# A change to a kernel

A Trainium2 kernel in raw Bass for eight cores. Each change is traced through the code before it is run; then its result is given, and at the end why.

## The inputs

From the reference program:

~~~python
D_MODEL = 1024
BATCH = 1
SEQ = 1024
DEPTH = 1
GRID_W = 64
CTX_LEN = 256
N_MLA_HEADS = 8
MLA_Q_RANK = 256
MLA_KV_RANK = 128
MLA_NOPE_DIM = 64
MLA_ROPE_DIM = 32
MLA_QK_DIM = MLA_NOPE_DIM + MLA_ROPE_DIM
MLA_V_DIM = 64
N_GLA_HEADS = 4
GLA_DK = 64
GLA_DV = 128
GLA_GATE_RANK = 16
GLA_GATE_NORM = 16.0
GLA_CHUNK = 64
D_FF = 2816
MACARON_WEIGHT = 0.5
Q_BLOCK = 128
ROPE_BASE = 10000.0
EPS = 1e-6
N_MOD = 9
D_MLA_OUT = N_MLA_HEADS * MLA_V_DIM
D_GLA_OUT = N_GLA_HEADS * GLA_DV
D_MIX = D_MLA_OUT + D_GLA_OUT
IN_SPLITS = (MLA_Q_RANK, MLA_KV_RANK + MLA_ROPE_DIM, N_GLA_HEADS * GLA_DK, N_GLA_HEADS * GLA_DK,
             D_GLA_OUT, D_GLA_OUT, 2 * GLA_GATE_RANK)
D_IN = 256 + 160 + 256 + 256 + 512 + 512 + 32
kernel_name = "hybrid_mla_gla_macaron_dit_block"
_drawn_inputs = setup_inputs
def setup_inputs(seed: int = 0) -> dict:
    key = jax.random.key(seed)
    ks = jax.random.split(key, 24)
    f32 = jnp.float32
    nrm = lambda k, shape, s: jax.random.normal(k, shape, f32) * s
    L, D = DEPTH, D_MODEL
    return {
        "x": nrm(ks[0], (BATCH, SEQ, D), 1.0),
        "c": nrm(ks[1], (BATCH, D), 1.0),
        "ctx": nrm(ks[2], (BATCH, CTX_LEN, D), 1.0),
        "c_ctx": nrm(ks[3], (D,), 1.0),
        "w_ada": nrm(ks[4], (L, D, N_MOD * D), 0.5 * D ** -0.5),
        "b_ada": nrm(ks[5], (L, N_MOD * D), 0.02),
        "norm_pre": 1.0 + nrm(ks[6], (L, 3, D), 0.05),
        "norm_post": 1.0 + nrm(ks[7], (L, 3, D), 0.05),
        "ffn1_w_in": nrm(ks[8], (L, D, 2 * D_FF), D ** -0.5),
        "ffn1_w_out": nrm(ks[9], (L, D_FF, D), D_FF ** -0.5),
        "ffn2_w_in": nrm(ks[10], (L, D, 2 * D_FF), D ** -0.5),
        "ffn2_w_out": nrm(ks[11], (L, D_FF, D), D_FF ** -0.5),
        "w_in": nrm(ks[12], (L, D, D_IN), D ** -0.5),
        "mla_q_norm": 1.0 + nrm(ks[13], (L, MLA_Q_RANK), 0.05),
        "mla_w_qb": nrm(ks[14], (L, MLA_Q_RANK, N_MLA_HEADS * MLA_QK_DIM), MLA_Q_RANK ** -0.5),
        "mla_kv_norm": 1.0 + nrm(ks[15], (L, MLA_KV_RANK), 0.05),
        "mla_w_kvb": nrm(ks[16], (L, MLA_KV_RANK, N_MLA_HEADS * (MLA_NOPE_DIM + MLA_V_DIM)), MLA_KV_RANK ** -0.5),
        "gla_w_a_fwd": nrm(ks[17], (L, GLA_GATE_RANK, N_GLA_HEADS * GLA_DK), GLA_GATE_RANK ** -0.5),
        "gla_b_a_fwd": nrm(ks[18], (L, N_GLA_HEADS * GLA_DK), 0.1),
        "gla_w_a_bwd": nrm(ks[19], (L, GLA_GATE_RANK, N_GLA_HEADS * GLA_DK), GLA_GATE_RANK ** -0.5),
        "gla_b_a_bwd": nrm(ks[20], (L, N_GLA_HEADS * GLA_DK), 0.1),
        "gla_norm": 1.0 + nrm(ks[21], (L, GLA_DV), 0.05),
        "w_out": nrm(ks[22], (L, D_MIX, D), D_MIX ** -0.5),
    }
def setup_inputs(seed=0):
    import zlib
    import numpy as np
    out = dict(_drawn_inputs(seed))
    spreads = {}
    factors = {'norm_post': 2.913,
     'mla_q_norm': 8.0,
     'mla_kv_norm': 8.0,
     'gla_b_a_fwd': 6.474,
     'gla_b_a_bwd': 6.363,
     'gla_norm': 20.797}
    for name, (base, spread) in spreads.items():
        noise = np.random.default_rng([zlib.crc32(name.encode()), seed]).standard_normal(out[name].shape)
        drawn = base * np.exp(spread * noise) if base else spread * noise
        out[name] = __import__('jax').numpy.asarray(drawn.astype(out[name].dtype))
    for name, factor in factors.items():
        out[name] = (out[name] * factor).astype(out[name].dtype)
    return out
~~~

## The kernel

This version passes the check below. Parts that the changes do not touch are left out, as marked.

~~~python
from contextlib import ExitStack
import numpy as np
import concourse.bass as bass
from concourse import mybir
CORES = 8
P = 128
D = 1024
DK = D // P
LAT = 1024
CTX = 256
TOK = LAT + CTX
FF = 2816
FJ = FF // P
HEADS, NOPE, ROPE, VD = 8, 64, 32, 64
# ... lines 15 to 18 left out
GRID_W = 64
EPS = 1e-6
GATE_NORM = 16.0
BANK = 512
# ... lines 23 to 35 left out
GROUPS = FF // 256
# ... lines 37 to 40 left out
def flat(ap):
    return ap.rearrange("p a b -> p (a b)")
def build(nc, x_t, cond, cond_cols, w_shift, w_ada, b_ada, pre, post, f1_in, f1_out, f2_in, f2_out, w_ks, w_tm, w_ow,
          rope_wa, consts_d, mask_d, gnorm_d, w_qb, w_kvb, w_out, out):
    with ExitStack() as ctx:
        def sem(name):
            return ctx.enter_context(nc.semaphore(name))
# ... lines 48 to 50 left out
        def put(name, shape, dt, at=None):
            size = int(np.prod(shape[1:])) * (1 if dt == U8 else 4)
            at = plan["at"] if at is None else at
            t = nc.alloc_sbuf_tensor_at(name, list(shape), dt, offset=at)
            plan["at"] = at + -(-size // 32) * 32
            assert plan["at"] <= end, (name, plan["at"] - end)
            return t
        bank = ctx.enter_context(nc.psum_tensor("bank", [P, 8, BANK], F32))
# ... lines 59 to 68 left out
        ident, tri = const_sb[:, 0:P], const_sb[:, P:3 * P].rearrange("p (a b) -> p a b", b=P)
# ... lines 70 to 78 left out
        def kb(n):
            return arena + n * 1024
# ... lines 81 to 121 left out
        h_tok = put("h_tok", [P, D], F32, at=kb(0))
# ... lines 123 to 187 left out
        wkv_hi = put("wkv_hi", [P, 2 * BANK], F32R, at=kb(153))
        wkv_lo = put("wkv_lo", [P, 2 * BANK], F32R)
# ... lines 190 to 193 left out
        wo_raw = put("wo_raw", [P, DK, D], F32, at=kb(40))
        wo_hi = put("wo_hi", [P, 3, D], F32R, at=kb(120))
        wo_lo = put("wo_lo", [P, 3, D], F32R)
        m_hi = put("m_hi", [P, DK, P], F32R, at=kb(27))
        m_lo = put("m_lo", [P, DK, P], F32R)
        rows = put("rows", [P, 3, D], F32, at=kb(177))
# ... lines 200 to 212 stand in the diff
        assert plan["at"] == kb(199)
        link_sem = {n: sem(f"{n}_link") for n in ("dve", "act", "pool")}
        count = {n: 0 for n in link_sem}
        def link(eng, name, ins):
            count[name] += 1
            ins.then_inc(link_sem[name], 1)
            eng.wait_ge(link_sem[name], count[name])
        EXP_LN = "natural_log_exp_and_others"
        consts_in = sem("consts_in")
        CONSTS = 16 * 4
        filled = sem("filled")
        CONST_FILLS = 3
        ada_in = [sem(f"ada_in{i}") for i in range(4)]
        ada_c_in, ada_c_cond_in, ada_c_silu, ada_c_mul, ada_c_sum = (
            sem(f"ada_c_{n}") for n in ("in", "cond_in", "silu", "mul", "sum"))
        cond_in, cond_silu, ada_mul, gains_done = (sem(n) for n in ("cond_in", "cond_silu", "ada_mul", "gains_done"))
        PARTS = (ada_a, ada_b)
        shift_mm, shift_out = sem("shift_mm"), sem("shift_out")
# ... lines 231 to 251 left out
        def shift_scalar(act):
            act.wait_ge(shift_mm, DK)
            act.activation(shift_rows[:, :], flat(bank[0:2, 4:6]), ACT.Copy).then_inc(shift_out, 1)
        def shift_vector(dve):
            dve.wait_ge(shift_mm, DK + 1)
            dve.tensor_tensor(mods[:, 0], bank[:, 3, 0:2 * DK].rearrange("p (k c) -> p k c", c=2), bada_sb[:, 0],
                              ALU.add).then_inc(gains_done, 1)
# ... lines 259 to 265 left out
        def ada_tile(dve, a, t):
# ... lines 267 to 273 left out
            for c in range(a.conds):
# ... lines 275 to 277 left out
                dve.tensor_tensor_reduce(out=a.junk[:, n % 2], in0=a.w[:, t % 4], in1=cond_all[c][:, :], scale=1.0,
                                         scalar=0.0, op0=ALU.mult, op1=ALU.add,
                                         accum_out=mods[:, m, k, c:c + 1]).then_inc(ada_mul, 1)
# ... lines 281 to 323 left out
        def ada_b_pool_mul(pool, n):
# ... lines 325 to 332 left out
            pool.tensor_tensor(ada_b_pool[:, n % 2], ada_b.w[:, 3], cond_all[c][:, :], ALU.mult).then_inc(ada_c_mul, 1)
# ... lines 334 to 342 left out
        def ada_c_pool(pool, n):
# ... lines 344 to 347 left out
            pool.tensor_tensor(ada_c_w[:, :], ada_c_w[:, :], ada_c_cond[:, :], ALU.mult).then_inc(ada_c_mul, 1)
# ... lines 349 to 354 left out
        class Norms:
            def __init__(self, n, room, steps, post_s, pre_s):
                self.room, self.steps, self.post_s, self.pre_s = room, steps, post_s, pre_s
                self.x_in = [sem(f"{n}_x_in{c}") for c in range(len(CHUNKS))]
                if self.posts():
                    self.added = (sem(f"{n}_added_even"), sem(f"{n}_added_odd"))
                self.hi, self.lo, self.squared, self.stat, self.rooted, self.scaled = (
                    sem(f"{n}_{x}") for x in ("hi", "lo", "squared", "stat", "rooted", "scaled"))
# ... lines 363 to 368 left out
        def norm_sum(pe, q, n, k):
# ... lines 370 to 373 left out
            pe.matmul(bank[:, norm_bank(q, n), 0:w], ones[:, :], norm_sq(q, n, k)[:, 0:w], start=(k == 0),
                      stop=(k == DK - 1)).then_inc(q.stat, 1)
# ... lines 376 to 378 left out
        def norm_square(act, q, n, k):
            kind, c = q.steps[n]
# ... lines 381 to 386 left out
            if n * DK + k >= 4 and not (q is n2 and n == 0):
                act.wait_ge(q.stat, n * DK + k - 3)
            act.activation(norm_sq(q, n, k)[:, 0:CHUNKS[c][1]], res[c][:, k], ACT.Square).then_inc(q.squared, 1)
        def norm_root(act, q, n):
            w = CHUNKS[q.steps[n][1]][1]
            act.wait_ge(q.stat, (n + 1) * DK)
# ... lines 393 to 404 left out
        def norm_scale(dve, q, n, k):
            kind, c = q.steps[n]
# ... lines 407 to 414 left out
            dve.scalar_tensor_tensor(out=y if kind == "post" else q.room.tmp[:, k % 2, 0:w], in0=y,
                                     scalar=gain[:, k, which:which + 1], in1=q.room.rstd[:, n % 2, 0:w],
                                     op0=ALU.mult, op1=ALU.mult).then_inc(q.scaled, 1)
        def norm_low(dve, q, n, k):
# ... lines 419 to 421 left out
            dve.scalar_tensor_tensor(out=a_lo[c][:, k], in0=q.room.tmp[:, k % 2, 0:w],
                                     scalar=mods[:, 3 * q.pre_s, k, which:which + 1],
                                     in1=a_hi[c][:, k].bitcast(F32), op0=ALU.add,
                                     op1=ALU.subtract).then_inc(q.lo, 1)
# ... lines 426 to 430 left out
        def pre_vector(dve, q, n, before=lambda k: None):
# ... lines 432 to 438 left out
        def post_vector(dve, q, n, before=lambda k: None):
# ... lines 440 to 473 left out
        def w1_low(dve, j, half, part=None):
# ... lines 475 to 477 left out
            ins = dve.tensor_tensor(w1_lo[:, half, x], w1_raw[:, half, x], w1_hi[:, half, x].bitcast(F32), ALU.subtract)
# ... lines 479 to 563 left out
        def ffn_scalar(act):
# ... lines 565 to 593 left out
            def last_hidden(c):
# ... lines 595 to 599 left out
                act.activation(u_f[:, x], bank[:, c, 0:w], ACT.Silu).then_inc(f_silu, 1)
# ... lines 601 to 608 left out
        def ffn_vector(dve, more):
# ... lines 610 to 613 left out
            def gated(j, half=None):
# ... lines 615 to 618 left out
                ins = dve.tensor_tensor(u_f[:, x], u_f[:, x], gate_value(1)[:, x], ALU.mult)
                if half != 0:
                    ins.then_inc(f_u, 1)
            def u_low(j, half=None):
# ... lines 623 to 625 left out
                ins = dve.tensor_tensor(u_lo[:, u_slot(j), x], u_f[:, x], u_hi[:, u_slot(j), x].bitcast(F32),
# ... lines 627 to 629 left out
            def last_gated(c):
# ... lines 631 to 634 left out
                dve.tensor_tensor(u_f[:, x], u_f[:, x], bank[:, 3 + c, 0:w], ALU.mult).then_inc(f_u, 1)
            def last_low(c):
# ... lines 637 to 639 left out
                dve.tensor_tensor(u_lo[:, u_slot(FJ - 1), x], u_f[:, x], u_hi[:, u_slot(FJ - 1), x].bitcast(F32),
                                  ALU.subtract).then_inc(f_u_lo, 1)
            def add(g, n):
# ... lines 643 to 647 left out
                else:
                    if n == 0:
                        dve.wait_ge(f_y_add, g * Y_STEPS)
                    ins = dve.tensor_tensor(y, y, acc, ALU.add)
# ... lines 652 to 689 left out
            for n in range(1, DK):
                add(PAIRS - 1, n)
# ... lines 692 to 694 left out
            post_vector(dve, n2, 0, before=lambda k: add(PAIRS - 1, DK + k))
            def add_last_chunk(k):
                for n in range(2 * k, min(2 * k + 2, DK)):
                    add(PAIRS - 1, 2 * DK + n)
            pre_vector(dve, n2, 1, before=add_last_chunk)
            for n in range(2, N2_STEPS):
                (post_vector if n2.steps[n][0] == "post" else pre_vector)(dve, n2, n)
        CTX_TILE = LAT // P
        def chunk_of(t):
# ... lines 704 to 709 stand in the diff
            [("gT", 0), ("zo", 0), ("tm", 0), ("kT", 0), ("ld", 0), ("ld", 1), ("tm", 1), ("lv", 0), ("ld", 2), ("G", 0),
             ("tm", 2), ("lv", 1), ("ld", 3), ("tm", 3), ("lv", 2), ("ld", 4)] +
            [("z", 1), ("z", 2), ("lv", 3), ("ld", 5), ("z", 3), ("R", 0), ("tm", 4)] + many("E", 1, 2, 3) +
            [("lv", 4), ("ld", 6), ("tm", 5), ("S", 0), ("z", 4), ("z", 5), ("lv", 5), ("ld", 7), ("tm", 6), ("z", 6),
             ("z", 7), ("lv", 6), ("R", 1), ("lv", 7), ("qd", 0), ("tm", 7)] + many("E", 4, 5, 6, 7) +
            [("kvs", 0), ("kvs", 1), ("tm", 8), ("T", 0), ("S", 1), ("z", 8), ("z", 9), ("kvs", 2), ("qT", 0), ("R", 2),
             ("wq", 0), ("wkv", 0), ("kvn", 0), ("tm", 9), ("rot", 0), ("K", 0), ("q", 0)] + many("E", 8, 9) +
            many("V", 0, 1) + [("s", 0)] + many("V", 2, 3) + [("max", 0), ("exp", 0), ("S", 2)] + many("V", 4, 5) +
# ... lines 718 to 732 stand in the diff
            elif kind == "tm":
                turn(("gv", i), 2 * (i % 2))
                turn(("gk", i), 2 * (i % 2) + 1)
            elif kind == "lv":
                turn(("lv", i, 0), 4)
                turn(("lv", i, 1), 5)
            elif kind in ("z", "E", "S", "T", "kvs", "V", "qT", "pv", "o"):
                turn((kind, i), 6 + six % 2)
                six += 1
            elif kind == "row":
                turn((kind, i, 0), 6)
                turn((kind, i, 1), 7)
        wide, wide_turns = 0, {}
        for kind, i in STEPS:
# ... lines 747 to 749 left out
        bank_full = [sem(f"bank_full{b}") for b in range(8)]
        bank_free = [sem(f"bank_free{b}") for b in range(8)]
        wide_full = [sem(f"wide_full{b}") for b in range(2)]
        wide_free = [sem(f"wide_free{b}") for b in range(2)]
# ... lines 754 to 758 left out
        def full(eng, name):
            b, n = turns[name]
            eng.wait_ge(bank_full[b], n + 1)
            return bank[:, b]
# ... lines 763 to 777 left out
        def wide_done(eng, name):
            g, n = wide_turns[name]
            eng.wait_ge(wide_full[g], n + 1)
            return flat(bank[:, 3 * g:3 * g + 3])
# ... lines 782 to 788 left out
        raw_in = [sem(f"raw_in{i}") for i in range(RAW)]
        TM_IN = 5
        tm_in = [sem(f"tm_in{i}") for i in range(TM_IN)]
        wq_in, wkv_in, mask_in, rope_in, gnorm_in = (sem(f"{n}_in") for n in ("wq", "wkv", "mask", "rope", "gnorm"))
        ow_hi_s, raw_hi, raw_lo, ow_mm, tm_hi_s, tm_lo_s, ga_out, own_ones, own_out, qa_scaled, gate_out = (
            sem(n) for n in ("ow_hi", "raw_hi", "raw_lo", "ow_mm", "tm_hi_s", "tm_lo_s", "ga_out", "own_ones", "own_out",
                             "qa_scaled", "gate_out"))
        zo_sp, zo_cum, lv_dif, lv_exp, lv_mul, diag_mul, qd_exp, qd_mul, z_sp, gla_r, kd_out, o_root = (
            sem(n) for n in ("zo_sp", "zo_cum", "lv_dif", "lv_exp", "lv_mul", "diag_mul", "qd_exp", "qd_mul", "z_sp", "gla_later",
                             "kd_out", "o_root"))
        kv_squared, kvn_out, kvn_hi_s, kvn_lo_s, wq_hi_s, wq_lo_s, wkv_hi_s, wkv_lo_s, qn_hi_s, qn_lo_s = (
            sem(n) for n in ("kv_squared", "kvn_out", "kvn_hi_s", "kvn_lo_s", "wq_hi_s", "wq_lo_s", "wkv_hi_s",
                             "wkv_lo_s", "qn_hi_s", "qn_lo_s"))
        q_raw, q_hi_s, q_lo_s, rot_hi, rot_lo, v_hi_s, k_hi_s, k_lo_s, s_max, p_hi_s, m_hi_s, m_lo_s = (
            sem(n) for n in ("q_raw", "q_hi_s", "q_lo_s", "rot_hi", "rot_lo", "v_hi_s", "k_hi_s", "k_lo_s", "s_max",
# ... lines 804 to 811 stand in the diff
        FFN1_DONE = PAIRS * Y_STEPS
# ... lines 813 to 820 stand in the diff
        wa = rope[0:2 * GRANK + 1, 0:2 * GATES]
        STAT = {"qa": 0, "decay": 8, "o": 16, "max": 24, "bias": 32, "sum": 40, "y": 48, "h": 49, "y2": 50}
        def stat(name, n=0, width=1):
            return stats[:, STAT[name] + n:STAT[name] + n + width]
        def split_of(l):
            if l < KS_LOADS:
# ... lines 827 to 861 left out
        def second_sync(sp):
# ... lines 863 to 884 left out
            sp.dma_start(gnorm_row[:, :], gnorm_d.partition_broadcast(P)).then_inc(gnorm_in, 16)
            full(sp, ("side", 2))
            sp.dma_start(mask_raw[:, :, :], mask_d).then_inc(mask_in, 16)
            sp.dma_start(wq_raw[:, :, :], w_qb).then_inc(wq_in, 16)
            full(sp, ("gk", 7))
            sp.dma_start(wkv_raw[:, :], w_kvb).then_inc(wkv_in, 16)
# ... lines 891 to 900 stand in the diff
            def g2_load(g):
# ... lines 902 to 916 stand in the diff
            def h(i):
                acc = claim(pe, ("h", i))
                pe.wait_ge(n2.rooted, 2)
                for k in range(4):
                    last = pe.transpose(acc[:, k * P:(k + 1) * P], res[0][:, 4 * i + k, 0:P], ident)
                last.then_inc(b_full(("h", i)), 1)
            def kv_or_side(name, c, m):
# ... lines 924 to 927 left out
                x = slice(m * P, (m + 1) * P)
# ... lines 929 to 1063 left out
            def K(pr):
# ... lines 1065 to 1071 left out
                last.then_inc(w_full(("K", pr)), 1)
# ... lines 1073 to 1091 left out
            def pv(h):
# ... lines 1093 to 1102 left out
                last.then_inc(b_full(("pv", h)), 1)
            def row(i):
                pe.wait_ge(gains_done, 4)
                col = (gain_post[:, 1], gain_pre[:, 2], mods[:, 6], gain_post[:, 2])[i]
                for half in range(2):
                    acc = claim(pe, ("row", i, half))
                    for k in range(4):
                        last = pe.matmul(acc[:, k * P:(k + 1) * P],
                                         col[:, 4 * half + k, 0:1].to_broadcast([P, P]), ident, start=True, stop=True)
                    last.then_inc(b_full(("row", i, half)), 1)
            def turned(acc, src):
                for k in range(DK):
                    last = pe.transpose(acc[:, k * P:(k + 1) * P], src[:, k * P:(k + 1) * P], ident)
                return last
            def mT(_):
# ... lines 1118 to 1120 left out
                turned(acc, mix).then_inc(w_full(("mT", 0)), 1)
# ... lines 1122 to 1130 left out
            for kind, i in PROJ + STEPS:
                if (kind, i) == ("side", 0):
                    norm_step(pe, n2, 4)
                if (kind, i) == ("kv", 1):
                    norm_step(pe, n2, 5)
                do.get(kind, skip)(i)
            assert wide % 2 == 0
            pe.wait_ge(wide_free[0], wide // 2)
            y = flat(bank[:, 0:2])
            for k in range(DK):
                pe.wait_ge(wo_lo_s, k + 1)
                pe.wait_ge(m_lo_s, 1)
                for c in range(2):
                    x = slice(c * BANK, (c + 1) * BANK)
# ... lines 1145 to 1162 stand in the diff
            def turn2(g):
                pe.wait_ge(u2_s, g + 1)
                acc = bank[:, 2 + g % 2]
                if g >= 2:
                    pe.wait_ge(u2_lo_s, g - 1)
                for i in range(2):
                    last = pe.transpose(acc[:, i * P:(i + 1) * P], u2[:, g % 2, i * P:(i + 1) * P], ident)
# ... lines 1170 to 1177 stand in the diff
                                      (g2_hi[:, g % 2, i, x], g2_lo[g % G_SLOTS][:, i, x]), g == 0 and i == 0,
                                      g == GROUPS - 1 and i == 1)
                last.then_inc(y2_mm, 1)
            for b in (6, 7):
                pe.wait_ge(bank_free[b], had[b])
            for g in range(GROUPS):
# ... lines 1184 to 1188 left out
            turn2(GROUPS - 1)
            project2(GROUPS - 2)
            project2(GROUPS - 1)
        def second_scalar(act):
            def copy(dst, src):
                return act.activation(dst, src, ACT.Copy)
# ... lines 1195 to 1201 left out
            def h(i):
# ... lines 1203 to 1206 left out
                copy(h_tok[:, i * BANK:(i + 1) * BANK], src).then_inc(b_free(("h", i)), 1)
            def kv(c):
                t0, w, _ = CHUNKS[c]
                src = full(act, ("kv", c))
                copy(kvx[:, t0:t0 + w], src[:, 0:w]).then_inc(b_free(("kv", c)), 1)
            def side_(c):
                t0, w, _ = CHUNKS[c]
                src = full(act, ("side", c))
                copy(side[0:2 * GRANK, t0:t0 + w], src[0:2 * GRANK, 0:w]).then_inc(ga_out, 1)
            def oa(_):
                src = full(act, ("oa", 0))
                copy(own[:, 0:BANK], src).then_inc(own_out, 1)
# ... lines 1219 to 1225 left out
            def ts(k):
# ... lines 1227 to 1229 left out
                copy(tm_hi[:, k], tm_raw[:, k]).then_inc(tm_hi_s, 1)
            def gT(_):
                src = full(act, ("gT", 0))
                copy(flat(gq[:, :, :]), src[:, 0:2 * P]).then_inc(b_free(("gT", 0)), 1)
            def kT(_):
                src = full(act, ("kT", 0))
                copy(flat(gk[:, :, :]), src[:, 0:2 * P]).then_inc(b_free(("kT", 0)), 1)
            def zo_(_):
                src = full(act, ("zo", 0))
                softplus(flat(zo[:, :, :]), src).then_inc(zo_sp, 1)
            def tm(t):
# ... lines 1241 to 1245 left out
                copy(kv_tok(t)[:, GATES:], src).then_inc(b_free(("gv", t)), 1)
                src = full(act, ("gk", t))
                copy(kv_tok(t)[:, 0:GATES], src[:, 0:GATES]).then_inc(b_free(("gk", t)), 1)
# ... lines 1249 to 1253 left out
            def qd(_):
                act.wait_ge(zo_cum, 2)
                act.activation(flat(zo[:, :, :]), flat(cum[:, :, :]), ACT.Exp, scale=1 / GATE_NORM).then_inc(qd_exp, 1)
# ... lines 1257 to 1272 left out
            def kvs(c):
                t0, w, _ = CHUNKS[c]
                if c == 0:
# ... lines 1276 to 1278 left out
                    act.activation(kv_sq[:, :], kvx[:, :], ACT.Square).then_inc(kv_squared, 1)
# ... lines 1280 to 1283 left out
            def wq(_):
                act.wait_ge(wq_in, 16)
                full(act, ("gk", 7))
                copy(wq_hi[:, :, :], wq_raw[:, :, :]).then_inc(wq_hi_s, 1)
            def wkv(_):
# ... lines 1289 to 1292 left out
                copy(wkv_hi[:, :], wkv_raw[:, :]).then_inc(wkv_hi_s, 1)
            def qT(_):
                freed(act, ("qT", 0))
                copy(qn_hi[:, :, :], qn[:, :, :]).then_inc(qn_hi_s, 1)
            def kvn(_):
                act.wait_ge(kvn_out, 1)
                copy(kvn_hi[:, :], kvx[:, :]).then_inc(kvn_hi_s, 1)
            def q(_):
                src = wide_done(act, ("q", 0))[:, 0:HEADS * P]
                copy(flat(q_f[0:NOPE]), src[0:NOPE]).then_inc(q_raw, 1)
                wide_freed(act, ("q", 0))
                copy(q_hi[0:QK], q_f[0:QK]).then_inc(q_hi_s, 1)
            def rot(_):
                for c in range(NCH):
                    freed(act, ("side", c))
                for slot in range(2):
                    copy(k_hi[NOPE:QK, slot], side[NOPE:QK, :]).then_inc(rot_hi, 1)
            def V(t):
                src = full(act, ("V", t))
                copy(v_hi[:, t], src).then_inc(v_hi_s, 1)
            def K(pr):
# ... lines 1314 to 1317 left out
                for hh in range(2):
                    copy(k_hi[0:NOPE, hh], src[hh * NOPE:(hh + 1) * NOPE, 0:TOK]).then_inc(k_hi_s, 1)
            def exp(h):
# ... lines 1321 to 1324 left out
                act.activation(probs[:, h % 2], src, ACT.Exp, scale=SCALE, bias=stat("bias", h),
                               accum_out=stat("sum", h)).then_inc(w_free(("s", h)), 1)
            def t_(h):
# ... lines 1328 to 1330 left out
                copy(p_hi[h % 2][:, :], src).then_inc(p_hi_s, 1)
# ... lines 1332 to 1340 left out
            def row(i):
                if i == 0:
                    freed(act, ("o", 0))
                for half in range(2):
                    src = full(act, ("row", i, half))
                    dst = rows[:, i] if i < 3 else row_last[:, :]
                    copy(dst[:, half * BANK:(half + 1) * BANK], src).then_inc(b_free(("row", i, half)), 1)
            def mT(_):
                src = wide_done(act, ("mT", 0))[:, 0:D]
                copy(flat(m_hi[:, :, :]), src).then_inc(m_hi_s, 1)
            def wo(k):
# ... lines 1352 to 1354 left out
                if k >= 3:
                    act.wait_ge(wo_mm, k - 2)
                copy(wo_hi[:, k % 3], wo_raw[:, k]).then_inc(wo_hi_s, 1)
# ... lines 1358 to 1362 left out
            def own_high(r):
# ... lines 1364 to 1367 left out
                copy(hi, src).then_inc(ow_hi_s, 1)
# ... lines 1369 to 1412 left out
            for kind, i in STEPS:
                do.get(kind, skip)(i)
            for k in range(2, DK):
                wo(k)
            def g1_high(g):
                loaded(act, g1_in, g)
                if g == 1:
# ... lines 1420 to 1426 stand in the diff
                    act.wait_ge(wo_mm, DK)
                if g >= 2:
                    act.wait_ge(y2_mm, g - 1)
                copy(g2_hi[:, g % 2], g2_raw[g % G_SLOTS][:, :, :]).then_inc(g2_hi_s, 1)
# ... lines 1431 to 1448 stand in the diff
                    act.wait_ge(u2_s, g - 1)
                act.activation(gate2[:, g % 2], bank[:, g % 2, 0:2 * P], ACT.Silu).then_inc(gate2_s, 1)
            def u2_high(g):
                act.wait_ge(t2_mm, g + 1)
                if g >= 2:
                    act.wait_ge(y2_mm, g - 1)
# ... lines 1455 to 1470 stand in the diff
                return dve.tensor_tensor(dst, src, hi.bitcast(F32), ALU.subtract)
            def side_(c):
                t0, w, _ = CHUNKS[c]
                src = full(dve, ("side", c))
                dve.wait_ge(ga_out, c + 1)
                r, sine = slice(NOPE, QK), slice(QK, P)
# ... lines 1477 to 1481 left out
                link(dve, "dve", dve.tensor_tensor(dst, src[r, 0:w], rope[r, t0:t0 + w], ALU.mult))
                link(dve, "dve", dve.tensor_tensor(src[r, 0:w], src[sine, 0:w], rope[sine, t0:t0 + w], ALU.mult))
                dve.tensor_tensor(dst, dst, src[r, 0:w], ALU.add).then_inc(b_free(("side", c)), 1)
            def oa(_):
                freed(dve, ("oa", 0))
                dve.tensor_scalar(q_a, q_a, stat("qa"), None, ALU.mult).then_inc(qa_scaled, 1)
            def ts(k):
                dve.wait_ge(tm_hi_s, k + 1)
                minus(tm_lo[:, k], tm_raw[:, k], tm_hi[:, k]).then_inc(tm_lo_s, 1)
            def zo_(_):
# ... lines 1492 to 1494 left out
                dve.scalar_tensor_tensor(out=logs, in0=src, scalar=0.0, in1=flat(zo[:, :, :]), op0=ALU.min,
                                         op1=ALU.subtract).then_inc(b_free(("zo", 0)), 1)
# ... lines 1497 to 1501 left out
                dve.tensor_tensor_scan(after[:, ::-1], keep[:, 1:2 * P + 1][:, ::-1], logs[:, 2 * P:][:, ::-1], 0.0,
                                       ALU.mult, ALU.add).then_inc(zo_cum, 1)
# ... lines 1504 to 1535 left out
            def G(_):
# ... lines 1537 to 1540 left out
                dve.scalar_tensor_tensor(out=g, in0=g, scalar=GDK ** -0.5, in1=gain, op0=ALU.mult,
                                         op1=ALU.mult).then_inc(gate_out, 1)
            def qd(_):
                dve.wait_ge(qd_exp, 1)
                q_of = q_dec[:, :, :].rearrange("p (a b) t -> p a b t", b=2)
                for d in range(2):
                    for hh in range(2):
                        r = slice(64 * hh, 64 * hh + 64)
                        dve.tensor_tensor(q_of[64 * d:64 * d + 64, :, hh], zo[r, 2 * d:2 * d + 2], gq[r],
                                          ALU.mult).then_inc(qd_mul, 1)
            def z(t):
# ... lines 1552 to 1557 left out
                dve.scalar_tensor_tensor(out=la[:, i], in0=src, scalar=0.0, in1=zt[:, t % 2], op0=ALU.min,
                                         op1=ALU.subtract).then_inc(b_free(("z", t)), 1)
            def R(c):
# ... lines 1561 to 1575 left out
                own_sum = gla_tf1 if c else gla_tot
# ... lines 1577 to 1580 left out
            def E(t):
# ... lines 1582 to 1587 left out
                for d in range(2):
                    e = decayed[:, t % 2, d * GATES:(d + 1) * GATES].rearrange("p (h k) -> p h k", k=GDK)
                    dve.scalar_tensor_tensor(out=kd[:, i, :, d], in0=k_of, scalar=flag(d, t), in1=e, op0=ALU.mult,
                                             op1=ALU.mult).then_inc(kd_out, 1)
            def S(c):
# ... lines 1593 to 1599 left out
                elif c == 1:
                    freed(dve, ("T", 0))
                    for h in range(GH):
                        ins = dve.scalar_tensor_tensor(out=state[:, h], in0=state[:, h], scalar=stat("decay", h),
                                                       in1=src[:, h * GDV:(h + 1) * GDV], op0=ALU.mult, op1=ALU.add)
                else:
                    ins = dve.tensor_tensor(whole, whole, src, ALU.add)
                ins.then_inc(b_free(("S", c)), 1)
            def o(_):
# ... lines 1609 to 1612 left out
                for h in range(GH):
                    x = slice(h * GDV, (h + 1) * GDV)
                    ins = dve.scalar_tensor_tensor(out=mix[:, GH * GDV + h * GDV:GH * GDV + (h + 1) * GDV],
# ... lines 1616 to 1618 left out
            def kvn(_):
                for c in range(NCH):
                    freed(dve, ("kvs", c))
                dve.scalar_tensor_tensor(out=kvx[:, :], in0=kvx[:, :], scalar=qk_norm[:, 2:3], in1=kv_r[:, :],
                                         op0=ALU.mult, op1=ALU.mult).then_inc(kvn_out, 1)
                dve.wait_ge(kvn_hi_s, 1)
                minus(kvn_lo[:, :], kvx[:, :], kvn_hi[:, :]).then_inc(kvn_lo_s, 1)
            def wq(_):
                dve.wait_ge(wq_hi_s, 1)
                minus(wq_lo[:, :, :], wq_raw[:, :, :], wq_hi[:, :, :]).then_inc(wq_lo_s, 1)
            def wkv(_):
                dve.wait_ge(wkv_hi_s, 1)
                minus(wkv_lo[:, :], wkv_raw[:, :], wkv_hi[:, :]).then_inc(wkv_lo_s, 1)
            def qT(_):
# ... lines 1633 to 1638 left out
                minus(qn_lo[:, :, :], qn[:, :, :], qn_hi[:, :, :]).then_inc(qn_lo_s, 1)
            def q(_):
# ... lines 1641 to 1647 left out
                dve.tensor_tensor(q_f[r], q_f[r], src[r], ALU.add).then_inc(w_free(("q", 0)), 1)
                dve.wait_ge(q_hi_s, 1)
                minus(q_lo[0:QK], q_f[0:QK], q_hi[0:QK]).then_inc(q_lo_s, 1)
            def V(t):
                src = full(dve, ("V", t))
                dve.wait_ge(v_hi_s, t + 1)
                minus(v_lo[:, t], src, v_hi[:, t]).then_inc(b_free(("V", t)), 1)
            def K(pr):
                src = wide_done(dve, ("K", pr))
                for hh in range(2):
                    dve.wait_ge(k_hi_s, 2 * pr + hh + 1)
                    minus(k_lo[0:NOPE, hh], src[hh * NOPE:(hh + 1) * NOPE, 0:TOK], k_hi[0:NOPE, hh])\
                        .then_inc(w_free(("K", pr)) if hh else k_lo_s, 1)
            def maximum(h):
                src = wide_done(dve, ("s", h))[:, 0:TOK]
                link(dve, "dve", dve.tensor_reduce(stat("max", h), src, AX.X, ALU.max))
                dve.tensor_scalar(stat("bias", h), stat("max", h), -SCALE, None, ALU.mult).then_inc(s_max, 1)
            def t_(h):
                src = wide_done(dve, ("t", h))[:, 0:TOK]
                dve.wait_ge(p_hi_s, h + 1)
                minus(p_lo[h % 2][:, :], src, p_hi[h % 2][:, :]).then_inc(w_free(("t", h)), 1)
            def pv(h):
# ... lines 1670 to 1674 left out
                dve.scalar_tensor_tensor(out=mix[:, x], in0=src[:, VD:2 * VD], scalar=stat("sum", h), in1=mix[:, x],
                                         op0=ALU.mult, op1=ALU.add).then_inc(b_free(("pv", h)), 1)
            def mT(_):
                src = wide_done(dve, ("mT", 0))[:, 0:D]
                dve.wait_ge(m_hi_s, 1)
                minus(flat(m_lo[:, :, :]), src, flat(m_hi[:, :, :])).then_inc(m_lo_s, 1)
            def wo(k):
                dve.wait_ge(wo_hi_s, k + 1)
                minus(wo_lo[:, k % 3], wo_raw[:, k], wo_hi[:, k % 3]).then_inc(wo_lo_s, 1)
            def skip(_):
                pass
            do = {"side": side_, "oa": oa, "ts": ts, "zo": zo_, "ld": ld, "lv": lv, "G": G, "qd": qd, "z": z, "R": R,
                  "E": E, "S": S, "o": o, "kvn": kvn, "wq": wq, "wkv": wkv, "qT": qT, "q": q, "V": V, "K": K,
                  "max": maximum, "t": t_, "pv": pv, "mT": mT, "wo": wo}
            for kind, i in PROJ + STEPS:
                do.get(kind, skip)(i)
            for k in range(2, DK):
                wo(k)
            def row_in(i):
# ... lines 1694 to 1717 stand in the diff
                if g >= 2:
                    dve.wait_ge(t2_mm, g - 1)
                dve.tensor_tensor(u2[:, g % 2], gate2[:, g % 2], bank[:, g % 2, 2 * P:], ALU.mult).then_inc(u2_s, 1)
            def u2_low(g):
                dve.wait_ge(u2_hi_s, g + 1)
                minus(flat(u2_lo[:, g % 2]), bank[:, 2 + g % 2, 0:2 * P], flat(u2_hi[:, g % 2])).then_inc(u2_lo_s, 1)
# ... lines 1724 to 1739 stand in the diff
                if l < KS_LOADS:
                    pool.wait_ge(raw_in[l % RAW], 16 * (l // RAW + 1))
                    pool.tensor_copy(hi, src).then_inc(raw_hi, 1)
                    pool.wait_ge(raw_hi, l + 1)
                else:
                    pool.wait_ge(ow_hi_s, l - KS_LOADS + 1)
                pool.tensor_tensor(lo, src, hi.bitcast(F32), ALU.subtract).then_inc(raw_lo, 1)
# ... lines 1747 to 1772 left out
            for l in range(LEVELS):
# ... lines 1774 to 1778 left out
                f, b = (halves(flat(diff[:, l % 2, 2 * d:2 * d + 2]), s) for d in range(2))
                q, k, ql, kl = (halves(flat(x), s) for x in (gq[:, :, :], gk[:, :, :], q_lev[:, l % 2], k_lev[:, l % 2]))
                pool.tensor_tensor(ql[:, :, 1], q[:, :, 1], f[:, :, 1], ALU.mult)
                pool.tensor_tensor(ql[:, :, 0], q[:, :, 0], b[:, :, 0], ALU.mult)
                pool.tensor_tensor(kl[:, :, 0], k[:, :, 0], f[:, :, 0], ALU.mult)
                pool.tensor_tensor(kl[:, :, 1], k[:, :, 1], b[:, :, 1], ALU.mult).then_inc(lv_mul, 1)
            for slot in range(2):
# ... lines 1786 to 1804 stand in the diff
            def x_load(c):
                t0, w, _ = CHUNKS[c]
                sp.dma_start(res[c][:, :, :], x_t[:, :, t0:t0 + w]).then_inc(n1.x_in[c], 16)
            sp.dma_start(cond_col[:, :, :], cond_cols).then_inc(cond_in, 16)
            for c in range(2):
                sp.dma_start(cond_all[c][:, :], cond[c].partition_broadcast(P)).then_inc(cond_in, 16)
# ... lines 1811 to 1902 left out
    at = np.cumsum([0, QRANK, KVRANK, ROPE, GATES, GATES, GH * GDV, GH * GDV, 2 * GRANK])
# ... lines 1904 to 1925 left out
    for core in range(CORES):
# ... lines 1927 to 1938 left out
def rope_table():
    t = np.arange(LAT, dtype=np.float32)
    freq = (np.float32(10000.0) ** (-np.arange(0, ROPE // 2, 2, dtype=np.float32) / np.float32(ROPE // 2)))
    row, col = np.floor(t / GRID_W).astype(np.float32), (t % GRID_W).astype(np.float32)
# ... lines 1943 to 1960 left out
~~~

## The check

Each version is built for the chip and then run in the instruction-level simulator with its race detector on. The run must end, and the outputs must be finite and agree with the reference within bounds. A version can fail by a data race, a semaphore race, a deadlock, NaN or inf, wrong values, a read of memory that it has not written, or a refusal by the build. The simulator fills memory that was never written with NaN and refuses most reads of bytes that still belong to an earlier tile.

## Change 1, to the kernel above

~~~diff
--- before.py
+++ after.py
@@ -200,13 +200,14 @@
         row_last = put("row_last", [P, D], F32, at=kb(35))
         tmp = put("tmp", [P, D], F32, at=kb(4))
         G_SLOTS = 4
-        g1_raw, g1_lo = ([put(f"g1_{n}{i}", [P, DK, BANK], dt, at=kb((72, 88, 144, 40)[i])) for i in range(G_SLOTS)]
+        g1_raw, g1_lo = ([put(f"g1_{n}{i}", [P, DK, BANK], dt, at=kb((153, 11, 72, 88)[i])) for i in range(G_SLOTS)]
                          for n, dt in (("raw", F32), ("lo", F32R)))
         g1_hi = [put(f"g1_hi{i}", [P, DK, BANK], F32R, at=kb((104, 56)[i])) for i in range(2)]
-        g2_raw, g2_lo = ([put(f"g2_{n}{i}", [P, 2, D], dt, at=kb((160, 168, 11, 19)[i])) for i in range(G_SLOTS)]
+        g2_raw, g2_lo = ([put(f"g2_{n}{i}", [P, 2, D], dt, at=kb((169, 144, 40, 48)[i])) for i in range(G_SLOTS)]
                          for n, dt in (("raw", F32), ("lo", F32R)))
         g2_hi = put("g2_hi", [P, 2, 2, D], F32R, at=kb(120))
         gate2 = put("gate2", [P, 2, 2 * P], F32, at=kb(8))
+        sq_junk = put("sq_junk", [P, D], F32, at=kb(193))
         u2 = put("u2", [P, 2, 2 * P], F32, at=kb(193))
         u2_hi = put("u2_hi", [P, 2, 2, P], F32R)
         u2_lo = put("u2_lo", [P, 2, 2, P], F32R)
@@ -704,6 +705,7 @@
             return 0 if t < 4 else 1 if t < 8 else 2
         def many(kind, *n):
             return [(kind, i) for i in n]
+        ROWS_AT = {4: (0, 1), 6: (2, 3)}
         PROJ = many("h", 0, 1) + [("kv", 0), ("side", 0), *many("ts", *range(DK)), ("oa", 0), ("kv", 1), ("side", 1),
                                   ("og", 0), ("kv", 2), ("side", 2)]
         STEPS = (
@@ -718,15 +720,14 @@
             [("s", 1)] + many("V", 6, 7) + [("max", 1), ("exp", 1)] + many("V", 8, 9) + [("K", 1), ("t", 0), ("o", 0)] +
             [x for h in range(2, HEADS) for x in [("s", h), ("max", h)] +
              ([("K", h // 2 + 1), ("exp", h), ("pv", h - 2), ("t", h - 1)] if h % 2 and h < HEADS - 1 else
-              [("exp", h), ("t", h - 1), ("pv", h - 2)])] +
-            [("t", HEADS - 1), ("pv", HEADS - 2), ("wo", 0), ("wo", 1), ("pv", HEADS - 1), ("mT", 0), ("row", 0)])
-        LATE = many("row", 1, 2, 3)
+              [("exp", h), *many("row", *ROWS_AT.get(h, ())), ("t", h - 1), ("pv", h - 2)])] +
+            [("t", HEADS - 1), ("pv", HEADS - 2), ("wo", 0), ("wo", 1), ("pv", HEADS - 1), ("mT", 0)])
         turns, had = {}, [0] * 8
         def turn(name, b):
             turns[name] = b, had[b]
             had[b] += 1
         six = 0
-        for kind, i in PROJ + STEPS + LATE:
+        for kind, i in PROJ + STEPS:
             if kind in ("h", "kv", "side", "oa", "og", "gT", "zo", "kT"):
                 turn((kind, i), {"h": i, "kv": (2, 0, 2)[i], "side": (3, 1, 3)[i], "oa": 4, "og": 5, "gT": 4, "zo": 5,
                                  "kT": 4}[kind])
@@ -804,8 +805,8 @@
                              "p_hi_s", "m_hi_s", "m_lo_s"))
         wo_in, wo_hi_s, wo_lo_s, wo_mm = (sem(f"wo_{n}") for n in ("in", "hi", "lo", "mm"))
         own_root, own_sum, aT_mm = (sem(n) for n in ("own_root", "own_sum", "aT_mm"))
-        g1_hi_s, g1_lo_dve, g1_lo_pool, g2_hi_s, g2_lo_s, h2_mm, gate2_s, u2_s, t2_mm, u2_hi_s, u2_lo_s, y2_mm = (
-            sem(n) for n in ("g1_hi_s", "g1_lo_dve", "g1_lo_pool", "g2_hi_s", "g2_lo_s", "h2_mm", "gate2_s", "u2_s",
+        g1_hi_s, g1_lo_s, g2_hi_s, g2_lo_s, h2_mm, gate2_s, u2_s, t2_mm, u2_hi_s, u2_lo_s, y2_mm = (
+            sem(n) for n in ("g1_hi_s", "g1_lo_s", "g2_hi_s", "g2_lo_s", "h2_mm", "gate2_s", "u2_s",
                              "t2_mm", "u2_hi_s", "u2_lo_s", "y2_mm"))
         stored = sem("stored")
         KS_LOADS, LOADS = 4, 20
@@ -813,8 +814,7 @@
         g_in = [(raw_in[i], -(-(LOADS - i) // RAW)) for i in range(RAW)]
         g_in += [(tm_in[i], -(-(DK - i) // TM_IN)) for i in range(2)]
         g1_in, g2_in = g_in[:G_SLOTS], g_in[G_SLOTS:]
-        def g1_dve(g):
-            return 6 if g else 2
+        HALVES = (slice(0, DK // 2), slice(DK // 2, DK))
         def loaded(eng, slots, g):
             s, before = slots[g % G_SLOTS]
             eng.wait_ge(s, 16 * (before + g // G_SLOTS + 1))
@@ -891,10 +891,7 @@
             freed(sp, ("o", 0))
             for k in range(DK):
                 sp.dma_start(wo_raw[:, k], w_out[k]).then_inc(wo_in, 16)
-            full(sp, ("pv", HEADS - 1))
             def g1_load(g):
-                if g == G_SLOTS - 1:
-                    sp.wait_ge(wo_lo_s, DK)
                 if g >= G_SLOTS:
                     sp.wait_ge(h2_mm, g - G_SLOTS + 1)
                 sp.dma_start(g1_raw[g % G_SLOTS][:, :, :], f2_in[g]).then_inc(g1_in[g % G_SLOTS][0], 16)
@@ -902,15 +899,24 @@
                 if g >= G_SLOTS:
                     sp.wait_ge(y2_mm, g - G_SLOTS + 1)
                 sp.dma_start(g2_raw[g % G_SLOTS][:, :, :], f2_out[g]).then_inc(g2_in[g % G_SLOTS][0], 16)
+            wide_done(sp, ("K", HEADS // 2 - 1))
             g1_load(0)
+            g2_load(0)
+            wide_done(sp, ("s", HEADS - 1))
             g1_load(1)
-            g2_load(0)
-            for g in range(GROUPS):
-                if g + 2 < GROUPS:
-                    g1_load(g + 2)
-                if g + 1 < GROUPS:
-                    g2_load(g + 1)
-            sp.wait_ge(own_sum, 3)
+            full(sp, ("pv", HEADS - 1))
+            g1_load(2)
+            g2_load(1)
+            g1_load(3)
+            sp.wait_ge(wo_lo_s, DK)
+            g2_load(2)
+            g2_load(3)
+            g1_load(G_SLOTS)
+            for g in range(G_SLOTS + 1, GROUPS):
+                g1_load(g)
+                g2_load(g - 1)
+            g2_load(GROUPS - 1)
+            sp.wait_ge(own_sum, 4)
             sp.dma_start(out, h_tok[:, :]).then_inc(stored, 16)
             sp.wait_ge(stored, 16)
         def second_tensor(pe):
@@ -1145,18 +1151,21 @@
                     last = split3(pe, y[:, x], (m_hi[:, k], m_lo[:, k]), (wo_hi[:, k % 3, x], wo_lo[:, k % 3, x]),
                                   k == 0, k == DK - 1)
                 last.then_inc(wo_mm, 1)
-            for _, i in LATE:
-                row(i)
-            pe.wait_ge(own_sum, 2)
-            turned(flat(bank[:, 3:5]), tmp).then_inc(aT_mm, 1)
+            for x in range(2):
+                pe.wait_ge(own_sum, x + 2)
+                for k in range(4):
+                    last = pe.transpose(bank[:, 3 + x, k * P:(k + 1) * P], tmp[:, x * BANK + k * P:x * BANK + (k + 1) * P],
+                                        ident)
+                last.then_inc(aT_mm, 1)
             def hidden2(g):
                 acc = bank[:, g % 2]
-                pe.wait_ge(m_lo_s, 2)
                 if g >= 2:
                     pe.wait_ge(u2_s, g - 1)
-                pe.wait_ge(g1_lo_dve, g + 1)
-                pe.wait_ge(g1_lo_pool, g + 1)
                 for k in range(DK):
+                    if k % 4 == 0:
+                        if g == 0:
+                            pe.wait_ge(m_lo_s, 2 + k // 4)
+                        pe.wait_ge(g1_lo_s, 2 * g + 1 + k // 4)
                     last = split3(pe, acc, (m_hi[:, k], m_lo[:, k]), (g1_hi[g % 2][:, k], g1_lo[g % G_SLOTS][:, k]),
                                   k == 0, k == DK - 1)
                 last.then_inc(h2_mm, 1)
@@ -1170,8 +1179,8 @@
                 last.then_inc(t2_mm, 1)
             def project2(g):
                 pe.wait_ge(u2_lo_s, g + 1)
-                pe.wait_ge(g2_lo_s, g + 1)
                 for i in range(2):
+                    pe.wait_ge(g2_lo_s, 2 * g + 1 + i)
                     for c in range(2):
                         x = slice(c * BANK, (c + 1) * BANK)
                         last = split3(pe, bank[:, 6 + c], (u2_hi[:, g % 2, i], u2_lo[:, g % 2, i]),
@@ -1420,7 +1429,8 @@
                     act.wait_ge(wo_lo_s, DK)
                 if g >= 2:
                     act.wait_ge(h2_mm, g - 1)
-                copy(g1_hi[g % 2][:, :, :], g1_raw[g % G_SLOTS][:, :, :]).then_inc(g1_hi_s, 1)
+                for x in HALVES:
+                    copy(g1_hi[g % 2][:, x], g1_raw[g % G_SLOTS][:, x]).then_inc(g1_hi_s, 1)
             def g2_high(g):
                 loaded(act, g2_in, g)
                 if g == 0:
@@ -1431,18 +1441,17 @@
             g1_high(0)
             y = flat(bank[:, 0:2])
             act.wait_ge(wo_mm, DK)
-            link(act, "act", act.activation(tmp[:, :], y, ACT.Square, accum_out=stat("y")))
+            link(act, "act", act.activation(sq_junk[:, :], y, ACT.Square, accum_out=stat("y")))
             root("y", D).then_inc(own_root, 1)
-            row(1)
-            row(2)
+            g2_high(0)
             act.wait_ge(own_sum, 1)
-            link(act, "act", act.activation(tmp[:, :], h_tok[:, :], ACT.Square, accum_out=stat("h")))
+            link(act, "act", act.activation(sq_junk[:, :], h_tok[:, :], ACT.Square, accum_out=stat("h")))
             root("h", D).then_inc(own_root, 1)
-            row(3)
+            act.preload_act_table_set("silu_and_others")
+            for x in range(2):
+                act.wait_ge(aT_mm, x + 1)
+                copy(flat(m_hi[:, HALVES[x]]), bank[:, 3 + x]).then_inc(m_hi_s, 1)
             g1_high(1)
-            act.wait_ge(aT_mm, 1)
-            copy(flat(m_hi[:, :, :]), flat(bank[:, 3:5])).then_inc(m_hi_s, 1)
-            act.preload_act_table_set("silu_and_others")
             def gate(g):
                 act.wait_ge(h2_mm, g + 1)
                 if g >= 2:
@@ -1455,16 +1464,17 @@
                 copy(flat(u2_hi[:, g % 2]), bank[:, 2 + g % 2, 0:2 * P]).then_inc(u2_hi_s, 1)
             for g in range(GROUPS):
                 gate(g)
+                if g >= 1:
+                    u2_high(g - 1)
                 if g + 2 < GROUPS:
                     g1_high(g + 2)
-                if g >= 1:
-                    u2_high(g - 1)
-                g2_high(g)
+                if g + 1 < GROUPS:
+                    g2_high(g + 1)
             u2_high(GROUPS - 1)
             act.wait_ge(y2_mm, GROUPS)
             y = flat(bank[:, 6:8])
             act.preload_act_table_set(EXP_LN)
-            link(act, "act", act.activation(tmp[:, :], y, ACT.Square, accum_out=stat("y2")))
+            link(act, "act", act.activation(sq_junk[:, :], y, ACT.Square, accum_out=stat("y2")))
             root("y2", D).then_inc(own_root, 1)
         def second_vector(dve):
             def minus(dst, src, hi):
@@ -1694,24 +1704,33 @@
                 for half in range(2):
                     freed(dve, ("row", i, half))
             def g1_low(g):
-                dve.wait_ge(g1_hi_s, g + 1)
-                x = slice(0, g1_dve(g))
-                minus(g1_lo[g % G_SLOTS][:, x], g1_raw[g % G_SLOTS][:, x], g1_hi[g % 2][:, x]).then_inc(g1_lo_dve, 1)
+                for i, x in enumerate(HALVES):
+                    dve.wait_ge(g1_hi_s, 2 * g + i + 1)
+                    minus(g1_lo[g % G_SLOTS][:, x], g1_raw[g % G_SLOTS][:, x], g1_hi[g % 2][:, x]).then_inc(g1_lo_s, 1)
+            def g2_low(g):
+                dve.wait_ge(g2_hi_s, g + 1)
+                for i in range(2):
+                    minus(g2_lo[g % G_SLOTS][:, i], g2_raw[g % G_SLOTS][:, i], g2_hi[:, g % 2, i]).then_inc(g2_lo_s, 1)
+            g1_low(0)
             y = flat(bank[:, 0:2])
+            dve.wait_ge(wo_mm, DK)
+            row_in(0)
+            link(dve, "dve", dve.tensor_tensor(tmp[:, :], y, rows[:, 0], ALU.mult))
             dve.wait_ge(own_root, 1)
-            row_in(0)
-            link(dve, "dve", dve.scalar_tensor_tensor(out=tmp[:, :], in0=y, scalar=stat("y"), in1=rows[:, 0],
-                                                      op0=ALU.mult, op1=ALU.mult))
-            dve.tensor_tensor(h_tok[:, :], h_tok[:, :], tmp[:, :], ALU.add).then_inc(own_sum, 1)
-            g1_low(0)
-            dve.wait_ge(own_root, 2)
+            dve.scalar_tensor_tensor(out=h_tok[:, :], in0=tmp[:, :], scalar=stat("y"), in1=h_tok[:, :], op0=ALU.mult,
+                                     op1=ALU.add).then_inc(own_sum, 1)
             row_in(1)
             row_in(2)
-            link(dve, "dve", dve.scalar_tensor_tensor(out=tmp[:, :], in0=h_tok[:, :], scalar=stat("h"), in1=rows[:, 1],
-                                                      op0=ALU.mult, op1=ALU.mult))
-            dve.tensor_tensor(tmp[:, :], tmp[:, :], rows[:, 2], ALU.add).then_inc(own_sum, 1)
-            dve.wait_ge(m_hi_s, 2)
-            minus(flat(m_lo[:, :, :]), flat(bank[:, 3:5]), flat(m_hi[:, :, :])).then_inc(m_lo_s, 1)
+            dve.wait_ge(own_sum, 1)
+            link(dve, "dve", dve.tensor_tensor(tmp[:, :], h_tok[:, :], rows[:, 1], ALU.mult))
+            dve.wait_ge(own_root, 2)
+            for x in range(2):
+                cols = slice(x * BANK, (x + 1) * BANK)
+                dve.scalar_tensor_tensor(out=tmp[:, cols], in0=tmp[:, cols], scalar=stat("h"), in1=rows[:, 2, cols],
+                                         op0=ALU.mult, op1=ALU.add).then_inc(own_sum, 1)
+            for x in range(2):
+                dve.wait_ge(m_hi_s, x + 2)
+                minus(flat(m_lo[:, HALVES[x]]), bank[:, 3 + x], flat(m_hi[:, HALVES[x]])).then_inc(m_lo_s, 1)
             def gated(g):
                 dve.wait_ge(h2_mm, g + 1)
                 dve.wait_ge(gate2_s, g + 1)
@@ -1724,16 +1743,18 @@
             g1_low(1)
             for g in range(GROUPS):
                 gated(g)
+                if g >= 1:
+                    u2_low(g - 1)
+                g2_low(g)
                 if g + 2 < GROUPS:
                     g1_low(g + 2)
-                if g >= 1:
-                    u2_low(g - 1)
             u2_low(GROUPS - 1)
+            row_in(3)
+            dve.wait_ge(y2_mm, GROUPS)
+            link(dve, "dve", dve.tensor_tensor(tmp[:, :], flat(bank[:, 6:8]), row_last[:, :], ALU.mult))
             dve.wait_ge(own_root, 3)
-            row_in(3)
-            link(dve, "dve", dve.scalar_tensor_tensor(out=tmp[:, :], in0=flat(bank[:, 6:8]), scalar=stat("y2"),
-                                                      in1=row_last[:, :], op0=ALU.mult, op1=ALU.mult))
-            dve.tensor_tensor(h_tok[:, :], h_tok[:, :], tmp[:, :], ALU.add).then_inc(own_sum, 1)
+            dve.scalar_tensor_tensor(out=h_tok[:, :], in0=tmp[:, :], scalar=stat("y2"), in1=h_tok[:, :], op0=ALU.mult,
+                                     op1=ALU.add).then_inc(own_sum, 1)
         def second_pool(pool):
             def part(l):
                 hi, lo, src = split_of(l)
@@ -1786,19 +1807,6 @@
                 pool.wait_ge(rot_hi, slot + 1)
                 pool.tensor_tensor(k_lo[NOPE:QK, slot], side[NOPE:QK, :], k_hi[NOPE:QK, slot].bitcast(F32),
                                    ALU.subtract).then_inc(rot_lo, 1)
-            def g1_low(g):
-                pool.wait_ge(g1_hi_s, g + 1)
-                x = slice(g1_dve(g), DK)
-                pool.tensor_tensor(g1_lo[g % G_SLOTS][:, x], g1_raw[g % G_SLOTS][:, x],
-                                   g1_hi[g % 2][:, x].bitcast(F32), ALU.subtract).then_inc(g1_lo_pool, 1)
-            g1_low(0)
-            g1_low(1)
-            for g in range(GROUPS):
-                if g + 2 < GROUPS:
-                    g1_low(g + 2)
-                pool.wait_ge(g2_hi_s, g + 1)
-                pool.tensor_tensor(g2_lo[g % G_SLOTS][:, :, :], g2_raw[g % G_SLOTS][:, :, :],
-                                   g2_hi[:, g % 2].bitcast(F32), ALU.subtract).then_inc(g2_lo_s, 1)
         block = ctx.enter_context(nc.Block())
         @block.sync
         def _(sp):
~~~

### Trace

1. Hunks in order.
- Layout: `g1_*` slots at 153, 11, 72, 88 KiB, `g2_*` at 169, 144, 40, 48, new `sq_junk` at 193.
- Steps: `ROWS_AT` moves rows 0-3 to heads 4 and 6, and `LATE` goes.
- Semaphores: `g1_lo_s` replaces two, and `HALVES` replaces `g1_dve`.
- SP: loads reordered and issued earlier, and `own_sum` 4 ends the run.
- PE: transposes, `hidden2` and `project2` wait by halves.
- ACT: Squares write `sq_junk`, and `g2_high` runs one group ahead.
- DVE: all low parts, and the multiply by `rows` comes before the root.
- Pool: its g1/g2 work goes.

2. Sizes. A g1 slot is 8*512*4 = 16 KiB: 153-169, 11-27, 72-88, 88-104. A g2 slot is 8 KiB: 169-177, 144-152, 40-48, 48-56. `g1_hi` takes 104-120 and 56-72, `g2_hi` 120-136, `rows` 177-189, `m_hi`/`m_lo` 27-35, `row_last` 35-39, `gate2` 8-10, `tmp` 4-8. No two streaming buffers overlap. The last put still ends at 193+2+2+2 = 199, so the assertion holds.

3. Does `sq_junk` (193-197) harm `u2` or `u2_hi`? The y and h Squares are linked on ACT. `gated(0)` writes `u2` after `gate2_s`, which is later on ACT. The y2 Square follows `act.wait_ge(y2_mm, GROUPS)`, by which time `turn2(10)`, `project2(10)` and `u2_low(10)` are done. `u2_lo` begins at 197.

4. Early loads. `g1_load(0)` overwrites `wkv_hi` and `wkv_lo` at 153-161 after `wide_done(sp, ("K", 3))`. With `HEADS` = 8, K(3) is issued at h = 5 and is the last K, and every V precedes it. PE matmuls complete in order, so these readers are finished. The tenants of 161-177, and of 11-27 when `("s", 7)` completes, are in left-out lines. `g1_load(2)`, `g2_load(1)` and `g1_load(3)` go after pv(7) into ranges that the old code also loaded after pv(7). `g2_load(2)` and `g2_load(3)` hit `wo_raw[0..3]` after `sp.wait_ge(wo_lo_s, DK)`, and a low part follows the high copy, so both readers are done.

5. Is every group loaded once? g1: 0, 1, 2, 3, 4, then 5..10. g2: 0, 1, 2, 3, then 4..9, then 10. Reuse: `g1_load(4)` waits for `h2_mm` 1 and `g2_load(4)` for `y2_mm` 1. Both are right for four slots, and each slot semaphore has one load in flight.

6. Rows in the middle of attention. PE order at h = 4: s4, row0, row1, t3, pv2. ACT: exp4, row0, row1. DVE: max4, t3, pv2. Row1 claims banks 6 and 7 after ACT frees row0, ACT needs exp4, and exp4 needs max4, which precedes t3 on DVE. No cycle appears. `had` counts these turns in the same `STEPS` order as the engines issue them. `rows[:, 0]` keeps `freed(act, ("o", 0))`, which protects whatever `o` used. The other tenants of 177-189 and 35-39 are not printed.

7. Counts. `own_sum`: 1 for h_tok, 2 and 3 for the halves of tmp, 4 at the end. PE waits `x + 2` and SP waits 4. `m_hi_s`: 1 from mT, then 2 and 3. `m_lo_s`: 1, 2, 3, against `2 + k // 4`. `own_root` is 1, 2, 3. `g1_lo_s` reaches 2g+2 and `g2_lo_s` 2g+2, matching `2 * g + 1 + ...`.

8. `g2_high(g+1)` in ACT trip g waits for `y2_mm >= g`, that is project2(g-1). Can that deadlock? The PE loop order is left out, but its tail `turn2(10)`, `project2(9)`, `project2(10)` indicates hidden2(g+1), turn2(g), project2(g-1) in trip g+1. hidden2(g+1) needs g1_high(g+1) from ACT trip g-1. turn2(g) needs gate(g), already issued. project2(g-1) needs u2_high(g-1), issued earlier in trip g, and g2_high(g-1). For g = 1 ACT wants project2(0), and g2_high(0) ran before the loop. For g = 5 it wants project2(4), with g2_high(4) from trip 3. For g = 9 it wants project2(8), with u2_high(8) before it. DVE trip g needs g2_high(g), from trip g-1, and g1_high(g+2), issued before the wait. SP needs older counts. No cycle.

9. In-place halves: DVE writes `g1_lo[:, 0:4]` after `g1_hi_s` 2g+1 while ACT reads raw 4:8, which is disjoint. `g2_low` waits for the whole g2 copy. `g1_high(1)` still waits for `wo_lo_s` 8 before it writes 56-72.

10. DVE chain. `tmp = y*rows0` is linked. The next instruction waits for `own_root` 1 and writes h_tok, and `own_sum` 1 precedes both the ACT Square of h_tok and the next tmp write. `own_root` 2 precedes the halves. Each has at most one PSUM tensor and three SBUF operands at full partitions, so all are legal. The algebra is unchanged: (y*row)*rstd + h. The tail needs `row_in(3)`, `y2_mm` 11 and `own_root` 3, all met.

11. Banks. The transposes write 3 and 4, last read for mT, and `m_lo_s` 1 was awaited. hidden2(0) overwrites bank 0 after `m_lo_s` 2, which follows the `aT`, `own_sum` and ACT chain, so both readers of y are done. turn2(1) writes bank 3 after hidden2 saw `m_lo_s` 3.

12. One overlap stays. After `wo_mm` 8, ACT's Square and DVE's multiply both read banks 0-1 with no order between them, and again banks 6-7 after `y2_mm` 11. The Trainium skill's PSUM page says two engines on one bank and quadrant collide on the chip, reads included. As memory accesses, however, two reads change no bytes. The race check concerns unordered conflicting accesses, and whether it counts read against read as a bank conflict is not settled by the printed lines.

13. The Copy calls after `preload_act_table_set("silu_and_others")` are safe, since the ScalarE page puts copy in every set. The last root is preceded by a preload of `EXP_LN`.

14. Weighing. Counts, slot reuse and loop order all close. The riskiest access is DVE's read of y beside ACT's. Its writers close by `dve.wait_ge(wo_mm, DK)`, and its overwriter by `m_lo_s`. Next come the early loads and rows over unprinted tenants. The forecast is a narrow pass; a bank conflict or a race would be the first failure otherwise.

Verdict before the run: it passes the check (chance of passing: 60 in 100).

### Result

The version failed with a data race.

~~~text
PsumBankConflict: PSUM bank conflict (core 0): DVE READ(bank) and the earlier Activation READ(bank) both use PSUM bank 0, partitions 0-31, and nothing orders them: the earlier instruction is Activation instruction #587 and engine DVE is only synchronized with Activation instructions through #586.
Prior Instruction I-2226 : ACT Activation wait:S[wo_mm]>=8 out=[dt.float32@sq_junk_192_set:[[1024, 128], [1, 1024]], dt.float32@stats_58_set+48:[[64, 128], [1, 1]]] in=[dt.float32@bank_set:[[4096, 128], [1, 1024]], 0, 1, 0] func=ActivationFunctionType.Square  update:S[act_link]++1
Current Instruction I-11633 : DVE TensorTensor wait:S[bank_free7]>=20 out=[dt.float32@tmp_171_set:[[1024, 128], [1, 1024]]] in=[dt.float32@bank_set:[[4096, 128], [1, 1024]], dt.float32@rows_169_set:[[3072, 128], [1, 1024]]] op=AluOpType.mult  update:S[dve_link]++1
~~~

## Trying a fix

Step 12 names this pair: ACT #587, the linked y Square reading from bank 0, and DVE's multiply by `rows[:, 0]`, synchronized only through #586. DVE must wait for the Square's completion, not the root; the y2 pair on banks 6-7 needs the same.

~~~diff
--- before.py
+++ after.py
@@ -805,5 +805,5 @@
                              "p_hi_s", "m_hi_s", "m_lo_s"))
         wo_in, wo_hi_s, wo_lo_s, wo_mm = (sem(f"wo_{n}") for n in ("in", "hi", "lo", "mm"))
-        own_root, own_sum, aT_mm = (sem(n) for n in ("own_root", "own_sum", "aT_mm"))
+        own_root, own_sum, aT_mm, y_read = (sem(n) for n in ("own_root", "own_sum", "aT_mm", "y_read"))
         g1_hi_s, g1_lo_s, g2_hi_s, g2_lo_s, h2_mm, gate2_s, u2_s, t2_mm, u2_hi_s, u2_lo_s, y2_mm = (
             sem(n) for n in ("g1_hi_s", "g1_lo_s", "g2_hi_s", "g2_lo_s", "h2_mm", "gate2_s", "u2_s",
@@ -1442,5 +1442,6 @@
             y = flat(bank[:, 0:2])
             act.wait_ge(wo_mm, DK)
-            link(act, "act", act.activation(sq_junk[:, :], y, ACT.Square, accum_out=stat("y")))
+            act.activation(sq_junk[:, :], y, ACT.Square, accum_out=stat("y")).then_inc(y_read, 1)
+            act.wait_ge(y_read, 1)
             root("y", D).then_inc(own_root, 1)
             g2_high(0)
@@ -1475,5 +1476,6 @@
             y = flat(bank[:, 6:8])
             act.preload_act_table_set(EXP_LN)
-            link(act, "act", act.activation(sq_junk[:, :], y, ACT.Square, accum_out=stat("y2")))
+            act.activation(sq_junk[:, :], y, ACT.Square, accum_out=stat("y2")).then_inc(y_read, 1)
+            act.wait_ge(y_read, 2)
             root("y2", D).then_inc(own_root, 1)
         def second_vector(dve):
@@ -1716,4 +1718,5 @@
             dve.wait_ge(wo_mm, DK)
             row_in(0)
+            dve.wait_ge(y_read, 1)
             link(dve, "dve", dve.tensor_tensor(tmp[:, :], y, rows[:, 0], ALU.mult))
             dve.wait_ge(own_root, 1)
@@ -1752,4 +1755,5 @@
             row_in(3)
             dve.wait_ge(y2_mm, GROUPS)
+            dve.wait_ge(y_read, 2)
             link(dve, "dve", dve.tensor_tensor(tmp[:, :], flat(bank[:, 6:8]), row_last[:, :], ALU.mult))
             dve.wait_ge(own_root, 3)
~~~

`y_read` reaches 1 and 2 when the two Squares complete, so each DVE read is ordered after ACT's, while the multiply still need not wait for the root. ACT waits on the same counts before using the sums. Neither Square waits for DVE's multiply, so no cycle arises. The one added semaphore replaces one that the change removed. A fault later in the streaming loop, hidden until now, is the remaining risk; the printed counts there close. Chance of passing: 83 in 100.

The patched version passed the check.

The pass confirms both bank pairs ordered, the y2 pair too, which the first message never reached; no run tested its hunk alone, and the patched version was not run on a chip. The patch cures the fault. It gives up the overlap of each Square with its multiply, which may still run beside the root. `dve.wait_ge(wo_mm, DK)` and `dve.wait_ge(y2_mm, GROUPS)` are now implied by `y_read` and harmless.

## Why change 1 failed

The rule that decides the case is in the Trainium skill's PSUM page: ScalarE-read against VectorE-read on one bank and quadrant was measured to collide, with error status 1004 and mostly wrong data in the colliding reads. A chip would be harmed whenever the streams overlap (this kernel was not run on one).

Before the change, DVE read `y` after `dve.wait_ge(own_root, 1)`, and the tail read after `dve.wait_ge(own_root, 3)`. Each root follows its linked Square.

The trace in hindsight. Step 12 found the exact pair and cited the right rule, then set it aside: "two reads change no bytes", and whether the check counts it "is not settled by the printed lines". The PSUM page includes reads against reads, so whether bytes change was the wrong test, and the check reports the unordered pair as a PSUM bank conflict, which the result counts as a data race. In the diff, `dve.wait_ge(own_root, 1)` moves from in front of the `y` read to behind it, which shows what had ordered it.

Step 10 stops short at "all met": it checked the tail's waits but not the ACT Square of the same banks, and it judged legality by the operands of each instruction alone. Step 14 then named "DVE's read of y beside ACT's" as the riskiest access but closed it only against its writers and its overwriter: `dve.wait_ge(wo_mm, DK)` orders DVE only after PE, and the forecast of a pass was wrong.

The patched version keeps the layout, loads and row placement that steps 4 and 6 left open, so those did not fail the check.

To carry over. When a change replaces a wait on one reader's result with a wait on the PSUM producer, check whether another engine reads the same bank and quadrant at that point. Reads of one bank and quadrant by two engines with no order between them are reported by the check as a bank conflict, and on the chip they collide whenever they overlap in time.
